# A change to a kernel

A Trainium2 kernel in raw Bass. Each change is traced through the code before it is run; then its result is given, and at the end why.

## The inputs

From the reference program:

~~~python
D_MODEL = 2048
BATCH = 1
SEQ = 256
DEPTH = 1
GRID_W = 64
WIN_R = 8
WIN_C = 16
ATTN_HEADS = 8
HEAD_DIM = 128
D_ATTN = ATTN_HEADS * HEAD_DIM
D_CONV = D_MODEL // 2
CONV_WIDTH = 31
CONV_PAD = CONV_WIDTH // 2
D_FF = -(-8 * D_MODEL // (3 * 256)) * 256
EPS = 1e-6
IN_SPLITS = [D_ATTN, D_ATTN, D_ATTN, D_CONV, D_CONV, D_MODEL, D_MODEL]
N_IN = sum(IN_SPLITS)
DEPTH_2 = 2
SB_HEADS = 8
SB_HEAD_DIM = 128
SB_WIDTH = SB_HEADS * SB_HEAD_DIM
POOL_WINDOWS = (2, 4, 8, 16)
POOL_GROUPS = len(POOL_WINDOWS)
POOL_WIDTH = D_MODEL - SB_WIDTH
POOL_GROUP_DIM = POOL_WIDTH // POOL_GROUPS
MIX_WIDTH = SB_WIDTH + POOL_WIDTH
EVEN_IN = 4 * SB_WIDTH + 2 * POOL_WIDTH
BLOCK_Q = 128
RWKV_HEAD_DIM = 64
RWKV_HEADS = D_MODEL // RWKV_HEAD_DIM
DECAY_LORA = 96
ICLR_LORA = 96
GN_EPS = 64e-5
L2_EPS = 1e-12
LN_EPS = 1e-5
DEEPNORM_ALPHA = (2 * DEPTH_2) ** 0.25
DEEPNORM_BETA = (8 * DEPTH_2) ** -0.25
N_EVEN = (DEPTH_2 + 1) // 2
N_ODD = DEPTH_2 // 2
_drawn_inputs = setup_inputs
def setup_inputs(seed=0):
    out = dict(first_inputs(seed))
    for name, value in second_inputs(seed + 1).items():
        if name != "x":
            out[name + "_2"] = value
    return out
def setup_inputs(seed=0):
    import zlib
    import numpy as np
    out = dict(_drawn_inputs(seed))
    spreads = {}
    factors = {'conv_ln_b': 3.09,
     'od_w1_2': 8.0,
     'od_w2_2': 8.0,
     'od_a0_2': 7.508,
     'od_k_k_2': 30.801,
     'od_k_a_2': 5.575,
     'od_gn_w_2': 6.726,
     'od_gn_b_2': 25.154}
    for name, (base, spread) in spreads.items():
        noise = np.random.default_rng([zlib.crc32(name.encode()), seed]).standard_normal(out[name].shape)
        drawn = base * np.exp(spread * noise) if base else spread * noise
        out[name] = __import__('jax').numpy.asarray(drawn.astype(out[name].dtype))
    for name, factor in factors.items():
        out[name] = (out[name] * factor).astype(out[name].dtype)
    return out
~~~

## The kernel

This version passes the check below. Parts that the changes do not touch are left out, as marked.

~~~python
from contextlib import ExitStack
import numpy as np
import concourse.bass as bass
from concourse import mybir
F32 = mybir.dt.float32
F32R = mybir.dt.float32r
ALU = mybir.AluOpType
ACT = mybir.ActivationFunctionType
AX = mybir.AxisListType
P = 128
NT = 256
DM = 2048
DT = 16
# ... lines 14 to 21 left out
RING = 4
RAW = 3
# ... lines 24 to 27 left out
for _n, _w in (("g_pre", 16), ("g_post", 16), ("b_dw", 8), ("cln_g", 8), ("cln_b", 8),
# ... lines 29 to 31 left out
    VEC[_n] = (_at, _w)
# ... lines 33 to 36 left out
for _n, _w in (("amask", 64), ("causal", 128), ("ncausal", 128), ("suffix", 128), ("ident", 128), ("ones", 128),
               ("heads", 128), ("reset", 256), ("nlow", 64), ("strict", 64),
               ("incl", 64), ("eps", 4)):
    CST[_n] = (_at, _w)
    _at += _w
NCST = _at
WEIGHTS = {"w_in": (2048, 9216), "w_attn_o": (1024, 2048), "w_conv_o": (1024, 2048), "w_out": (2048, 2048),
           "w_gate_up": (2048, 11264), "w_down": (5632, 2048), "ev_w_in": (2048, 6144),
           "ev_w_out": (2048, 2048), "w_r": (2048, 2048), "w_k": (2048, 2048), "w_v": (2048, 2048),
           "w_g": (2048, 2048), "w_o": (2048, 2048)}
ORDER = [("w_in", [6, 8, 7, 9, 0, 2, 4, 1, 3, 5] + list(range(10, 18))), ("w_attn_o", list(range(4))),
         ("w_conv_o", list(range(4))), ("w_out", list(range(4))),
         ("w_gate_up", [s + 11 * g for s in range(11) for g in range(2)]),
         ("w_down", list(range(4))), ("ev_w_in", [0, 2, 4, 6, 1, 3, 5, 7, 8, 9, 10, 11]),
         ("ev_w_out", list(range(4))), ("w_k", list(range(4))), ("w_r", list(range(4))),
# ... lines 52 to 58 stand in the diff
    U0[_n], N0[_n] = len(UNITS), len(SLABS)
    _kus = WEIGHTS[_n][0] // 512
    _half = [h for s in _ss for h in (2 * s, 2 * s + 1)]
    if _n == "w_gate_up":
        _half = [h + 22 * g for h in range(22) for g in range(2)]
    for _i in range(0, len(_half), 2):
        _m = len(SLABS)
        SLABS += [(_n, _half[_i]), (_n, _half[_i + 1])]
        if _i // 2 in BY_TURNS.get(_n, ()):
            UNITS += [(_m + h, k) for k in range(_kus) for h in range(2)]
        else:
            UNITS += [(_m + h, k) for h in range(2) for k in range(_kus)]
    U1[_n] = len(UNITS)
NU = len(UNITS)
KUS = {_n: WEIGHTS[_n][0] // 512 for _n in U0}
ENDS = {u: n for u, (n, k) in enumerate(UNITS) if k == KUS[SLABS[n][0]] - 1}
END = {n: u for u, n in ENDS.items()}
SOLO = range(N0["w_g"], N0["w_g"] + 8)
PAIR = [0 if n in SOLO[:7] else n % 2 for n in range(len(SLABS))]
HALF_V = N0["w_v"] + 4
def is_whole(n):
    return SLABS[n][0] in WHOLE and n < HALF_V
def _evacuations():
    out, c = [], {"ev": 0, "eva": 0}
    for n, (name, _) in enumerate(SLABS):
        key = "eva" if is_whole(n) and name != "w_r" else "ev"
        c[key] += 1
# ... lines 86 to 94 stand in the diff
    NTH.append(_c)
    _c += not is_whole(_m)
W0, WS, W1 = U0["w_k"], U0["w_v"] + 16, U1["w_v"]
MORE_RAW = 2
def _landings():
    held, uses, out = [-1] * (RAW + MORE_RAW), [0] * (RAW + MORE_RAW), []
    for u, (n, _) in enumerate(UNITS):
        if is_whole(n):
            continue
        more = U0["w_out"] <= u < U1["w_down"]
# ... lines 105 to 109 left out
LANDING = _landings()
OPEN = U1["w_g"] - 6
# ... lines 112 to 130 left out
SLOT, PRIOR, SPLIT = _slots()
# ... lines 132 to 192 left out
BASE, STATE, OUTS, BONUS, NORMED = _counts_of_chains()
# ... lines 194 to 209 left out
    for task, first, units, n in rows:
# ... lines 211 to 222 left out
POST = {"p1": 0, "p2": 1}
# ... lines 224 to 231 left out
def build_block(nc, d, out):
    ctx = ExitStack()
    with ctx:
# ... lines 235 to 245 left out
        ctx.enter_context(nc.sbuf_tensor("fence", [P, (limit - base) // 4], F32))
# ... lines 247 to 269 left out
        wH = [at(f"wH{i}", ring0 + 4096 * (RAW + i), [P, 4, 256], F32R) for i in range(RING)]
        wL = [at(f"wL{i}", ring0 + 4096 * (RAW + RING + i), [P, 4, 256], F32R) for i in range(RING)]
        dw = [at(f"dw{i}", ring0 + 4096 * (RAW + RING * (i % 2) + i // 2), [P, 4, 256]) for i in range(2 * RING)]
        GP = [ctx.enter_context(nc.psum_tensor(f"GP{i}", [P, 2, 2, 256], F32))[:] for i in range(2)]
        SB = [ctx.enter_context(nc.psum_tensor(f"SB{i}", [P, 512], F32))[:] for i in range(4)]
        x = blk("x", 0, 0, [P, DT, NT])
        def both(name, b, n, apart=1):
# ... lines 277 to 295 left out
        f1 = blk("f1", 7, 0, [P, DT, NT])
        sq1 = blk("sq1", 4, 0, [P, 4, NT])
        sum1 = blk("sum1", 4, 4096, [P, 2, NT])
# ... lines 299 to 306 left out
        f2 = blk("f2", 1, 0, [P, DT, NT])
        sq3 = blk("sq3", 2, 0, [P, 4, NT])
        sum3 = blk("sum3", 2, 4096, [P, 2, NT])
# ... lines 310 to 344 left out
        X = blk("X", 7, 0, [P, 64, 64])
# ... lines 346 to 370 left out
        for pa, pb, pc in places:
            sets.append(dict(
                M34=pa[:, 0:512].rearrange("p (j h t) -> p j h t", j=4, h=2),
                M2=pa[:, 512:1024].rearrange("p (j h t) -> p j h t", j=4, h=2),
                BK=pb[:, 0:512].rearrange("p (j s) -> p j s", j=4),
                UV=pb[:, 512:1024].rearrange("p (j h t) -> p j h t", j=4, h=2),
# ... lines 377 to 385 left out
        def turns_behind(u):
            t0 = 8 * (u - U0["w_g"])
            return [3 * ((t + 1) * ROUNDS // 32 - t * ROUNDS // 32) for t in range(t0, t0 + 8)]
        def turn_at(u):
            return 3 * (8 * (u - U0["w_g"]) * ROUNDS // 32)
        def two(n, h):
            return GP[PAIR[n]][:, :, h]
        def tile_range(u, first):
            return range(min(2 * u + 5, DT + 1) if u else first, min(2 * u + 7, DT + 1))
        def sync_program(e):
# ... lines 396 to 399 left out
            for i, (n, ku) in enumerate(UNITS):
# ... lines 401 to 404 left out
                else:
                    m = NTH[i]
                    k, _, prior = LANDING[m]
# ... lines 408 to 425 left out
        def scalar_program(e):
            def split(u):
                for i in range(SPLIT[u - 1] if u else 0, SPLIT[u]):
# ... lines 429 to 431 left out
                    k, uses, _ = LANDING[m]
# ... lines 433 to 455 left out
            def stream(name, empty=None, tiles=None, turn=None, late=None):
                for u in range(U0[name], U1[name]):
                    if u not in WITHIN and U0[name] not in EARLY and u not in GATED:
                        split(u)
                    if tiles and u < U0[name] + 9:
                        tiles(u - U0[name])
                    elif U0[name] in EARLY:
                        split(u)
                    if turn:
                        before_last = turn_at(u) + sum(turns_behind(u)[:7])
                        if u in ENDS and before_last - 1 in NORM_TURNS:
                            before_last -= 1
                        for t in range(turn_at(u), before_last):
                            turn(t)
                    if u in ENDS:
                        n = ENDS[u]
                        empty(n, SLABS[n][1], n - N0[name])
                    if turn:
                        for t in range(before_last, turn_at(u + 1)):
                            turn(t)
                    if late and u in ENDS:
                        late(ENDS[u], ENDS[u] - N0[name])
                    side(u)
            def emptied(n):
                key, count = EMPTIED[n]
                e.wait_ge(s[key], count)
            def low(n, o):
                e.wait_ge(s["unit"], END[n] + 1)
                e.copy(o, two(n, 1)).then_inc(s["lh"], 1)
# ... lines 485 to 565 left out
            def empty_ao(n, sl, j):
                if j > 1:
                    e.wait_ge(s["aw"], j - 1)
                low(n, sc[j % 2])
            def empty_conv(n, sl, j):
# ... lines 571 to 574 left out
                low(n, sc[j % 2])
                split(END[n])
                e.wait_ge(s["mg"], j + 1)
                e.copy(mH[:, 2 * j:2 * j + 2, :], ga[:, 2 * j:2 * j + 2, :]).then_inc(s["mh"], 1)
            def empty_post(fb, sqb, total, key):
                def empty(n, sl, j):
# ... lines 581 to 588 stand in the diff
                    e.activation(to, o, ACT.Square).then_inc(s["p_sq"], 1)
                return empty
            def inverse_root(o, i, eps, scale, done, count):
                e.activation(o, i, ACT.Ln, bias=C("eps")[:, eps:eps + 1], scale=scale).then_inc(s[done], 1)
                e.wait_ge(s[done], count + 1)
                e.activation(o, o, ACT.Exp, scale=-0.5).then_inc(s[done], 1)
            def post_rt(key):
                e.wait_ge(s["p_st"], 2 * POST[key] + 2)
                inverse_root(rsA, SB[0][:, 0:256], 0, 1.0 / DM, "p_rt", 2 * POST[key])
            def u2_tile(i):
                if i < DT:
                    if i == 0:
                        e.wait_ge(s["unit"], U1["w_out"])
# ... lines 602 to 639 left out
            def x_tile(i):
                if i < DT:
                    if i == 0:
                        e.wait_ge(s["unit"], U1["w_down"])
# ... lines 644 to 691 left out
            def empty_ln(key, y, part):
                def empty(n, sl, j):
                    if key == "l2" and j == 0:
                        for k in range(3):
# ... lines 696 to 704 stand in the diff
                e.wait_ge(s[key + "_st"], 1)
                e.activation(rsA, SB[0][:, 0:256], ACT.Copy, scale=1.0 / (0.75 * DM)).then_inc(s[key + "_m"], 1)
                yield
                for q in range(3):
                    e.wait_ge(s[key + "_y"], q + 2)
                    e.activation(sqb[:, 4 * q:4 * q + 4, :], y[:, 4 * q:4 * q + 4, :], ACT.Square).then_inc(s[key + "_sq"], 1)
                    yield
                e.wait_ge(s[key + "_s"], 7)
                e.activation(sqb[:, 12:14, :], y[:, 12:14, :], ACT.Square).then_inc(s[key + "_sq"], 1)
# ... lines 714 to 720 stand in the diff
                e.wait_ge(s[key + "_t"], 2)
                inverse_root(rsB, rsB, 1, 1.0, key + "_m", 2)
            def norm_pair(key, which, i, y, outx, done):
                e.wait_ge(s[key + "_u"], NORMED_BY["times", i // 2])
# ... lines 725 to 733 left out
            def mix(m, which, to, free):
                if free:
                    e.wait_ge(s["unit"], free)
# ... lines 737 to 747 left out
            def halves():
                for r in range(9):
                    if r < 8:
                        e.wait_ge(s["unit"], W1 - 8 + 2 * (r // 2) + 2)
# ... lines 752 to 854 left out
            def job(k, n, c, g):
                t_ = sets[k]
                p0, a0, _, _ = BASE[k][n]
# ... lines 858 to 875 left out
            def norm(k, n, c, h):
                p0, a0, d0, _ = BASE[k][n]
# ... lines 878 to 891 left out
            def turn(t):
                if t < len(TURNS) and TURNS[t] is not None:
                    next(chains[TURNS[t]])
# ... lines 895 to 916 left out
            stream("w_gate_up", empty_gu, around_split("w_gate_up", u2_tile, 1))
# ... lines 918 to 920 left out
            stream("ev_w_in", empty_ev, around_split("ev_w_in", x_tile, 0))
# ... lines 922 to 934 left out
        def vector_program(e):
            def tt(o, a, b, op):
                return e.tensor_tensor(o, a, b, op)
# ... lines 938 to 962 left out
            def stream(name, empty, tiles=None, turn=None, behind=None):
                for u in range(U0[name], U1[name]):
                    if u not in WITHIN and U0[name] not in EARLY and u not in GATED:
                        split(u)
                    if tiles and u < U0[name] + 9:
                        tiles(u - U0[name])
                    elif U0[name] in EARLY:
                        split(u)
                    if turn:
                        before_last = turn_at(u) + sum(turns_behind(u)[:7])
                        for t in range(turn_at(u), before_last):
                            turn(t)
                    if u in ENDS:
                        n = ENDS[u]
                        empty(n, SLABS[n][1], n - N0[name])
                    if turn:
                        for t in range(before_last, before_last + turns_behind(u)[7]):
                            turn(t)
                    if behind and u - 1 in ENDS and ENDS[u - 1] >= N0[name]:
                        behind(ENDS[u - 1] - N0[name])
                    side(u)
            def emptied(n):
                key, count = EMPTIED[n]
                e.wait_ge(s[key], count)
            def high(n, o):
                e.wait_ge(s["lh"], HALVED[n])
                tt(o, two(n, 0), o, ALU.add).then_inc(s["ev"], 1)
# ... lines 990 to 1033 left out
            def conv():
                o_ = VEC["w_dw"][0]
                for j in range(8):
# ... lines 1037 to 1039 left out
                    for tap in range(1, 31):
                        e.wait_ge(s["cv"], 31 * j + tap)
                        stt(acc[:, j, :], z[:, j, tap:tap + 256], vec[:, o_ + j * 31 + tap:o_ + j * 31 + tap + 1],
                            acc[:, j, :], ALU.mult, ALU.add).then_inc(s["cv"], 1)
# ... lines 1044 to 1046 left out
                tt(csq[:, 0:4, :], acc[:, 0:4, :], acc[:, 4:8, :], ALU.add).then_inc(s["cv"], 1)
                e.wait_ge(s["cv"], 249)
                tt(csq[:, 0:2, :], csq[:, 0:2, :], csq[:, 2:4, :], ALU.add).then_inc(s["cv"], 1)
                yield
            def attention(hh):
# ... lines 1052 to 1056 left out
                for h in range(4 * hh, 4 * hh + 4):
# ... lines 1058 to 1062 left out
                    for tk in range(2):
                        bb = bias[:, h, 2 - 2 * tk:6 - 2 * tk, :].rearrange("p r c -> p (r c)")
                        stt(s_[:, tk, :], b[:, tk * 256:tk * 256 + 256], SCALE, bb, ALU.mult, ALU.add).then_inc(s["at_dve"], 1)
# ... lines 1066 to 1082 left out
            def conv_norm():
# ... lines 1084 to 1088 left out
                tt(csq[:, 0:4, :], csq[:, 0:4, :], csq[:, 4:8, :], ALU.add).then_inc(s["cv"], 1)
                e.wait_ge(s["cv"], 251)
                tt(csq[:, 0:2, :], csq[:, 0:2, :], csq[:, 2:4, :], ALU.add).then_inc(s["cv"], 1)
# ... lines 1092 to 1103 left out
            def empty_ao(n, sl, j):
                q = slice(2 * j, 2 * j + 2)
                high(n, sc[j % 2])
                emptied(n)
                e.wait_ge(s["ga"], 4 + j + 1)
                tt(ga[:, q, :], ga[:, q, :], sc[j % 2], ALU.mult).then_inc(s["aw"], 1)
            def empty_conv(n, sl, j):
                q = slice(2 * j, 2 * j + 2)
                high(n, sc[j % 2])
                emptied(n)
                e.wait_ge(s["ga"], 13 + j)
                tt(gq(j), gq(j), sc[j % 2], ALU.mult).then_inc(s["aw"], 1)
                e.wait_ge(s["aw"], 8 + j + 1)
                tt(ga[:, q, :], ga[:, q, :], gq(j), ALU.add).then_inc(s["mg"], 1)
                split(END[n])
                e.wait_ge(s["mh"], j + 1)
# ... lines 1120 to 1126 stand in the diff
                    if 0 < j < 7:
                        e.wait_ge(s["p_sq"], 8 * POST[key] + j + 1)
                        if j > 1:
                            e.wait_ge(s["sq_sum"], SUMMED[key] + j - 1)
# ... lines 1131 to 1136 stand in the diff
                e.wait_ge(s["p_f"], 16 * POST[key] + i + 1)
                tt(x[:, i, :], x[:, i, :], fb[:, i, :], ALU.add).then_inc(s[done], 1)
            def u2_tile(i):
                if i < DT:
                    post_tile(i, f1, "g_post", "p1", "h1")
# ... lines 1142 to 1145 left out
            def scale2():
                for _ in range(8):
# ... lines 1148 to 1154 left out
            def empty_gu(n, sl, j):
                high(n, (hf if j % 2 else sgf)[:, 2 * (j // 2 % 2):2 * (j // 2 % 2) + 2, :])
# ... lines 1157 to 1187 left out
            def sticks(hh):
# ... lines 1189 to 1193 left out
                for h in range(4 * hh, 4 * hh + 4):
# ... lines 1195 to 1200 left out
                    tt(l_, l_, st2, ALU.add).then_inc(s["sk_dve"], 1)
# ... lines 1202 to 1212 left out
                    for c in (0, 256):
                        tt(a_[:, c:c + P], a_[:, c:c + P], C("ncausal"), ALU.add).then_inc(s["sk_dve"], 1)
# ... lines 1215 to 1222 left out
            def pool_windows():
# ... lines 1224 to 1227 left out
                for g in range(4):
# ... lines 1229 to 1231 left out
                    for j in range(g + 1):
                        k = 1 << j
                        e.wait_ge(s["pw"], n)
                        tt(pw[j % 2][:, :, 16:272], src[:, :, 16:272], src[:, :, 16 - k:272 - k], ALU.add).then_inc(s["pw"], 1)
# ... lines 1236 to 1264 left out
            def empty_ln(key, y, outx, part, total):
                def empty(n, sl, j):
                    q = slice(2 * j, 2 * j + 2)
                    if j < 6:
                        high(n, y[:, q, :])
                        emptied(n)
                        if key == "l2" and j % 2 == 0:
                            e.wait_ge(s["xb"], 16 * (j // 2 + 1))
                        stt(y[:, q, :], outx[:, q, :], ALPHA, y[:, q, :], ALU.mult, ALU.add).then_inc(s[key + "_s"], 1)
                        if j:
                            e.wait_ge(s[key + "_s"], j + 1)
# ... lines 1276 to 1281 stand in the diff
                        tt(y[:, q, :], y[:, q, :], two(n, 0), ALU.add).then_inc(s["ev"], 1)
                        emptied(n)
                        tt(y[:, q, :], y[:, q, :], part, ALU.add).then_inc(s[key + "_s"], 1)
                return empty
            def centre(key, y, outx, sqb):
                e.wait_ge(s[key + "_m"], 1)
                if key == "l2":
                    e.wait_ge(s["xb"], 64)
                stt(y[:, 12:16, :], outx[:, 12:16, :], ALPHA, rep(rsA, 4), ALU.mult, ALU.subtract).then_inc(s[key + "_y"], 1)
                yield
                e.wait_ge(s[key + "_s"], 6)
# ... lines 1293 to 1296 left out
                for q in (1, 2):
# ... lines 1298 to 1300 left out
                    tt(sqb[:, 0:4, :], sqb[:, 0:4, :], sqb[:, 4 * q:4 * q + 4, :], ALU.add).then_inc(s["y_sum"], 1)
                e.wait_ge(s["y_sum"], SUMMED[key] + 7)
                tt(sqb[:, 0:2, :], sqb[:, 0:2, :], sqb[:, 2:4, :], ALU.add).then_inc(s["y_sum"], 1)
# ... lines 1304 to 1327 left out
            def rest(m, which, p, to):
                for i in (2 * p, 2 * p + 1):
                    e.wait_ge(s["part"], 16 * m + i + 1)
                    stt(to[:, i, 1:256], x[:, i, 0:255], V("mu", 16 * which + i), to[:, i, 1:256],
                        ALU.mult, ALU.add).then_inc(s["mixd"], 1)
# ... lines 1333 to 1336 left out
            def parts_v():
                for q in range(4):
                    qs = slice(4 * q, 4 * q + 4)
                    e.wait_ge(s["unit"], WS - 4 + q + 1)
# ... lines 1341 to 1350 left out
            def zero():
                e.wait_ge(s["unit"], W1 - 4)
# ... lines 1353 to 1461 left out
            def job(k, n, c, g):
                t_ = sets[k]
                p0, _, d0, _ = BASE[k][n]
# ... lines 1465 to 1477 left out
                if c < 3:
# ... lines 1479 to 1481 left out
                    if c:
                        tt(q, q, pt, ALU.add).then_inc(s[f"jd{k}"], 1)
# ... lines 1484 to 1488 left out
            def norm(k, n, c, h):
                p0, a0, d0, _ = BASE[k][n]
# ... lines 1491 to 1493 left out
                stt(o_, banks[k][0].rearrange("p (j t) -> p j t", j=8), -1.0 / 64, o_, ALU.mult, ALU.add).then_inc(s[f"jd{k}"], 1)
# ... lines 1495 to 1501 left out
                tt(o_, o_, V("gn_b", 8 * h, 8).unsqueeze(2).to_broadcast([P, 8, 64]), ALU.add).then_inc(s[f"jd{k}"], 1)
# ... lines 1503 to 1505 left out
                tt(o_, o_, vv[:, es, cs], ALU.add).then_inc(s[f"jd{k}"], 1)
# ... lines 1507 to 1510 left out
            def turn(t):
                if t < len(TURNS) and TURNS[t] is not None:
                    next(chains[TURNS[t]])
# ... lines 1514 to 1531 left out
            tasks = {"scale1": scale1(), "bias": bias_task(), "conv": conv(), "attention0": attention(0),
                     "attention1": attention(1), "conv_norm": conv_norm(), "scale2": scale2(), "sticks0": sticks(0),
                     "sticks1": sticks(1), "pool_windows": pool_windows(), "pool_mix": pool_mix(),
                     "centre1": centre("l1", y1, x, sq4), "centre2": centre("l2", y2, x2, sq5),
                     "mix1": mix(1, 0, xr), "mix2": mix(2, 3, xk), "mix3": mix(3, 5, xr), "parts_v": parts_v(),
                     "halves": halves(), "zero": zero(), "lora1": lora1(), "kk": kk(), "decay": decay(), "solve": solve(), "gate": gate()}
            chains = [chain(k) for k in range(3)]
            for i in range(5):
                u_tile(i)
            stream("w_in", empty_in, lambda u: [u_tile(i) for i in tile_range(u, 5)])
            stream("w_attn_o", empty_ao)
            stream("w_conv_o", empty_conv)
            stream("w_out", empty_post(f1), behind=squares(sq1, sum1, "p1"))
            split(U0["w_gate_up"])
            post_rs("p1")
            u2_tile(0)
            stream("w_gate_up", empty_gu, ahead_of_split("w_gate_up", u2_tile, 1))
            stream("w_down", empty_post(f2), behind=squares(sq3, sum3, "p2"))
            split(U0["ev_w_in"])
            post_rs("p2")
            stream("ev_w_in", empty_ev, ahead_of_split("ev_w_in", x_tile, 0))
            stream("ev_w_out", empty_ln("l1", y1, x, wp[0], ysum1))
            ts(omu, V("mu", 0, 96), -1.0, 1.0, ALU.mult, ALU.add).then_inc(s["omu"], 1)
            norm_head("l1", y1)
            for p in norm_steps("l1", y1):
# ... lines 1557 to 1562 left out
            e.wait_ge(s["unit"], W1)
# ... lines 1564 to 1566 left out
            stream("w_g", empty_g, turn=turn)
            stream("w_o", empty_ln("l2", y2, x2, stage, ysum2))
            norm_head("l2", y2)
            for _ in norm_steps("l2", y2):
                pass
        def gpsimd_program(e):
# ... lines 1573 to 1576 left out
            def stream(name, empty=None, tiles=None, turn=None):
                for u in range(U0[name], U1[name]):
                    if tiles and u < U0[name] + 9:
                        tiles(u - U0[name])
                    if turn:
                        for t in range(turn_at(u), turn_at(u) + sum(turns_behind(u))):
                            turn(t)
                    if u in ENDS and empty:
                        n = ENDS[u]
                        empty(n, n - N0[name])
                    side(u)
# ... lines 1588 to 1653 left out
            def job(k, n, c, g):
                p0, _, _, g0 = BASE[k][n]
# ... lines 1656 to 1658 left out
                else:
                    e.wait_ge(s["ev"], EMPTIED[N0["w_r"] + 7][1])
                    e.wait_ge(s["zero"], 6)
                e.tensor_tensor(t_["U0"], rh[:, ps_, cs], ka[:, 16 * g + c:16 * g + 16:4, :], ALU.mult).then_inc(s[f"jg{k}"], 1)
                e.wait_ge(s[f"jg{k}"], g0 + 1)
                e.tensor_tensor(t_["U0"], t_["U0"], V("r_k", 4 * g, 4).unsqueeze(2).to_broadcast([P, 4, 64]),
                                ALU.mult).then_inc(s[f"jg{k}"], 1)
# ... lines 1666 to 1681 left out
            def turn(t):
                if t < len(TURNS) and TURNS[t] is not None:
                    next(chains[TURNS[t]])
# ... lines 1685 to 1689 left out
            e.wait_ge(s["unit"], U1["w_down"])
# ... lines 1691 to 1693 left out
            e.wait_ge(s["unit"], U1["ev_w_out"])
# ... lines 1695 to 1703 left out
            for q, later in enumerate((1, 4, 9, 14)):
                e.wait_ge(s["unit"], U0["w_o"] + later)
                if q:
                    e.wait_ge(s["xb"], 16 * q)
                e.dma_start(x2[:, 4 * q:4 * q + 4, :], x_dram[:, 4 * q:4 * q + 4, :]).then_inc(s["xb"], 16)
        def tensor_program(e):
            def mm(o, l, r, start, stop):
                return e.matmul(o, l, r, start=start, stop=stop, skip_group_check=True)
# ... lines 1712 to 1714 left out
            def stat(o, tiles, start, stop):
                for i, t_ in enumerate(tiles):
                    ins = mm(o, C("ones"), t_, start and i == 0, stop and i == len(tiles) - 1)
                return ins
            def side(u):
                for task in PLAN[u]:
                    if task in tasks:
                        next(tasks[task], None)
            def emptied(n):
                key, count = EMPTIED[n]
# ... lines 1725 to 1732 stand in the diff
                        e.wait_ge(s["jd2"], BASE[2][-1][2])
# ... lines 1734 to 1770 stand in the diff
                if behind:
                    if name not in ("ev_w_out", "w_o"):
                        kept_busy(4, cst, SB[3])
                    for n in (last - 2, last - 1):
                        if END[n] > U1[name] - 3:
                            behind(n - first)
            def stream_whole(name, x_, ready, slabs=8):
                for u in range(U0[name], U0[name] + slabs * KUS[name]):
                    n, ku = UNITS[u]
                    if ku == 0:
                        emptied(max(m for m in range(n) if PAIR[m] == PAIR[n]))
                    if u % 2 == 0:
                        e.wait_ge(s[f"dr{(u - W0) // 2 % 4}"], 64 * ((u - W0) // 8 + 1))
                    for k in range(4):
                        kt = 4 * ku + k
                        if n == N0[name]:
                            ready(kt)
                        for c in range(2):
                            ins = mm(GP[PAIR[n]][:, c, 0, :], dw[(u - W0) % 8][:, k, c * P:(c + 1) * P], x_[:, kt, :],
                                     kt == 0, kt == DT - 1)
                    ins.then_inc(s["unit"], 1)
                    side(u)
            def ready_in(sem, first=0):
                def ready(kt):
                    e.wait_ge(s[sem], first + kt + 1)
# ... lines 1796 to 1799 left out
            def scale(x_, psum, first, late):
# ... lines 1801 to 1803 left out
                for q in range(4):
                    if q == 0:
                        e.wait_ge(s["cst"], 16)
                    e.wait_ge(s["sq"], first + q + 1)
# ... lines 1808 to 1811 left out
            def attention(hh):
                e.wait_ge(s["val"], 20 if hh else 14)
                for tk in range(2):
# ... lines 1815 to 1817 left out
                    for j in range(4):
                        ins = turned(SB[2 + tk][:, j * P:(j + 1) * P], vF[:, 4 * hh + j, tk * P:(tk + 1) * P])
                    ins.then_inc(s["at_vt"], 1)
# ... lines 1821 to 1823 left out
                for h in range(4 * hh, 4 * hh + 4):
# ... lines 1825 to 1827 left out
                    for tk in range(2):
                        ins = mm(b[:, tk * 256:tk * 256 + 256], qk[:, h, tk * P:(tk + 1) * P], qk[:, 8 + h, :], True, True)
                    ins.then_inc(s["at_pe"], 1)
# ... lines 1831 to 1836 left out
                    for kt in range(2):
                        for tk in range(2):
                            ins = turned(SB[2][:, kt * 256 + tk * P:kt * 256 + tk * P + P], s_[:, tk, kt * P:(kt + 1) * P])
                    ins.then_inc(s["at_pe"], 1)
# ... lines 1841 to 1845 left out
                    for kt in range(2):
                        ins = mm(SB[3][:, 0:256], vT[:, kt, h * P:(h + 1) * P], pT[:, kt, :], kt == 0, kt == 1)
# ... lines 1848 to 1860 left out
            def post_stat(sqb, total, key):
                def behind(j):
# ... lines 1863 to 1865 left out
                    if j == 7:
                        e.wait_ge(s["p_sq"], 8 * POST[key] + 8)
                        stat(SB[0][:, 0:256], [sqb[:, 2 + i, :] for i in range(2)], False, True).then_inc(s["p_st"], 1)
                return behind
            def sticks(hh):
                emptied(N0["ev_w_in"] + (13 if hh else 5))
                for tk in range(2):
# ... lines 1873 to 1876 left out
                    for j in range(4):
                        ins = turned(SB[tk][:, j * P:(j + 1) * P], v2F[:, 4 * hh + j, tk * P:(tk + 1) * P])
                    ins.then_inc(s["sk_vt"], 1)
# ... lines 1880 to 1882 left out
                for h in range(4 * hh, 4 * hh + 4):
# ... lines 1884 to 1888 left out
                    mm(b[:, 256:384], qk2[:, 8 + h, P:256], qk2[:, h, P:256], True, True).then_inc(s["sk_pe"], 1)
# ... lines 1890 to 1896 left out
                    mm(sf[:, 256:384], C("suffix"), l_[:, 256:384], True, True).then_inc(s["sk_pe"], 1)
# ... lines 1898 to 1902 left out
                    mm(o_[:, P:256], v2T[:, 1, h * P:(h + 1) * P], a_[:, 256:384], False, True).then_inc(s["sk_pe"], 1)
                    yield
            def pool_mix():
                yield
                for g in range(4):
# ... lines 1908 to 1912 left out
                    for m in range(2):
                        for kt in range(2):
                            ins = mm(b[:, 256 * m:256 * m + 256], wp[g % 2][:, kt, m * P:(m + 1) * P],
                                     pu[:, 2 * g + kt, 16:272], kt == 0, kt == 1)
                    ins.then_inc(s["pp"], 1)
                    yield
                    yield
            def ln_sum(key, total):
                def behind(j):
# ... lines 1922 to 1924 left out
                return behind
            def centre(key, y, sqb):
                for _ in range(6):
                    yield
                e.wait_ge(s["y_sum"], SUMMED[key] + 8)
                stat(SB[1][:, 0:256], [sqb[:, i, :] for i in range(2)], True, False).then_inc(s[key + "_q"], 1)
                e.wait_ge(s[key + "_m"], 1)
                e.wait_ge(s[key + "_s"], 7)
# ... lines 1933 to 1939 stand in the diff
                e.wait_ge(s[key + "_sq"], 5)
                stat(SB[1][:, 0:256], [sqb[:, 14 + i, :] for i in range(2)], False, True).then_inc(s[key + "_q"], 1)
            def lora1():
                yield
                yield
                for t in range(16):
                    for n in (2 * t, 2 * t + 1):
# ... lines 1947 to 1950 left out
                        mm(SB[2 * j][0:96, 0:256], lw[j][0][:, i, :], lm[n % 4], i == 0, i == 15).then_inc(s["lo_pe"], 1)
                    yield
            def lora2():
                for j in range(2):
                    e.wait_ge(s["lo_h"], j + 1)
                    for i in range(0, DT, 2):
# ... lines 1957 to 1960 left out
                        for k in range(2):
                            ins = mm(b[:, 256 * k:256 * k + 256], lw[j][1][:, (i + k) * P:(i + k + 1) * P],
                                     stage[0:96, j, :], True, True)
                        ins.then_inc(s["lo_b"], 1)
                        yield
            def kk():
                for q in range(4):
                    yield
                    e.wait_ge(s["kk_a"], 5 * q + 5)
                    for m in range(2):
# ... lines 1971 to 1974 left out
                        mm(SB[2 * m], C("heads"), fl(TQ[0][:, 2 * m:2 * m + 2, :]), True, True).then_inc(s["kk_pe"], 1)
                    yield
                    yield
            def solve():
                for i in range(8):
# ... lines 1980 to 1985 left out
                    for u in range(8 * i, 8 * i + 8):
                        for h in range(2):
                            ins = mm(b[half(h), 64 * (u % 8):64 * (u % 8) + 64],
                                     al[half(h), u // 4, 64 * (u % 4):64 * (u % 4) + 64], be[half(h), u, :], True, True)
                    ins.then_inc(s["sv_pe"], 1)
# ... lines 1991 to 1996 left out
                for i in range(4):
# ... lines 1998 to 2000 left out
                    for u in range(16):
                        for h in range(2):
                            r = slice(64 * h + 32, 64 * h + 64)
                            ins = mm(b[64 * h:64 * h + 32, 32 * u:32 * u + 32], X[r, 16 * i + u, 0:32],
                                     X[r, 16 * i + u, 32:64], True, True)
                    ins.then_inc(s["sv_pe"], 1)
# ... lines 2007 to 2011 left out
                    for u in range(16):
                        for h in range(2):
                            r = slice(64 * h, 64 * h + 32)
                            ins = mm(b[r, 32 * u:32 * u + 32], T11[r, 16 * i + u, :], z_[r, u, :], True, True)
# ... lines 2016 to 2018 left out
            def job(k, n, c, g):
# ... lines 2020 to 2030 left out
                for j in range(4):
                    for h, b in enumerate((b0, b1)):
                        ins = mm(b.rearrange("p (w j t) -> p w j t", w=2, j=4)[:, :, j, :],
# ... lines 2034 to 2037 left out
                for j in range(4):
                    ins = turned(b0[:, P * j:P * j + P], both_[:, 4 * (4 * g + j) + c, :])
# ... lines 2040 to 2045 left out
                for j in range(4):
                    v_ = v0 + 256 * (4 * g + j) + 64 * c
                    ins = turned(b1[:, P * j:P * j + P], vflat[:, v_ - 64:v_ + 64])
# ... lines 2049 to 2060 left out
                for j in range(4):
                    for h in range(2):
                        ins = mm(b1[half(h), 64 * j:64 * j + 64], M2[:, j, h, :], UV[:, j, h, :], j == 0 and not c, True)
# ... lines 2064 to 2067 left out
                for j in range(4):
                    for h, b in enumerate((b0, b1)):
                        ins = mm(b[0:64, 64 * j:64 * j + 64], X[half(h), 16 * g + 4 * j + c, :], U0_[half(h), j, :], True, True)
# ... lines 2071 to 2077 left out
                for j in range(4):
                    for h in range(2):
                        ins = mm(b0[half(h), 64 * j:64 * j + 64], UV[:, j, h, :], M34[:, j, h, :], j == 0 and not c, True)
                ins.then_inc(jp, 1)
                if c < 3:
                    for j in range(4):
                        for h in range(2):
                            ins = mm(b1[half(h), 64 * j:64 * j + 64], BK[:, j, 64 * h:64 * h + 64], UV[:, j, h, :], True, True)
                    ins.then_inc(jp, 1)
                yield
            def norm(k, n, c, h):
                _, a0, d0, _ = BASE[k][n]
# ... lines 2090 to 2104 left out
            def turn(t):
                if t == 0:
                    e.wait_ge(s["ev"], EMPTIED[N0["w_r"] + 7][1])
                    e.wait_ge(s["sv_dve"], 27)
                    emptied(N0["w_v"] + 7)
                if t < len(TURNS) and TURNS[t] is not None:
                    next(chains[TURNS[t]])
            def ready_fours(sem, first):
                def ready(kt):
                    if kt % 4 == 0:
                        e.wait_ge(s[sem], first + kt // 4 + 1)
# ... lines 2116 to 2118 left out
            def ready_pairs(sem):
                def ready(kt):
                    if kt % 2 == 0:
                        e.wait_ge(s[sem], kt // 2 + 1)
# ... lines 2123 to 2163 left out
        def _(e):
# ... lines 2165 to 2194 left out
    col, key = i[:, None] % 64, np.arange(64)[None, :]
# ... lines 2196 to 2258 left out
~~~

## The check

Each version is built for the chip and then run in the instruction-level simulator with its race detector on. The run must end, and the outputs must be finite and agree with the reference within bounds. A version can fail by a data race, a semaphore race, a deadlock, NaN or inf, wrong values, a read of memory that it has not written, or a refusal by the build. The simulator fills memory that was never written with NaN and refuses most reads of bytes that still belong to an earlier tile.

## Change 1, to the kernel above

~~~diff
--- before.py
+++ after.py
@@ -52,7 +52,6 @@
          ("w_v", list(range(4))), ("w_g", list(range(4))), ("w_o", list(range(4)))]
 BY_TURNS = {"w_in": (0,), "w_out": (0,), "w_gate_up": (0,), "ev_w_in": (0,), "ev_w_out": (0,), "w_k": (0,),
             "w_v": (3,), "w_o": (0,)}
-TILE_TURNS = ("w_gate_up", "ev_w_in", "w_o")
 WHOLE = ("w_k", "w_r", "w_v")
 UNITS, SLABS, U0, N0, U1 = [], [], {}, {}, {}
 for _n, _ss in ORDER:
@@ -86,9 +85,11 @@
         out.append((key, c[key]))
     return out
 EMPTIED = _evacuations()
+LAST = {"p1": N0["w_out"] + 7, "p2": N0["w_down"] + 7, "l1": N0["ev_w_out"] + 7, "l2": N0["w_o"] + 7}
+ONE_SUM = set(LAST.values())
 HALVED, _c = [], 0
 for _n in range(len(SLABS)):
-    _c += not is_whole(_n)
+    _c += not is_whole(_n) and _n not in ONE_SUM
     HALVED.append(_c)
 NTH, _c = [], 0
 for _m, _ in UNITS:
@@ -581,8 +582,12 @@
                     if j == 7:
                         e.preload_act_table_set("natural_log_exp_and_others")
                     o = fb[:, 2 * j:2 * j + 2, :]
-                    low(n, o)
-                    emptied(n)
+                    if n in ONE_SUM:
+                        o = two(n, 0)
+                        e.wait_ge(s["unit"], END[n] + 1)
+                    else:
+                        low(n, o)
+                        emptied(n)
                     if j > 2:
                         e.wait_ge(s["sq_sum"], SUMMED[key] + j - 2)
                     to = sqb[:, 2 * (j % 2):2 * (j % 2) + 2, :] if j else total
@@ -696,9 +701,7 @@
                             e.wait_ge(s[f"jp{k}"], BASE[k][-1][0])
                     if j < 6:
                         low(n, y[:, 2 * j:2 * j + 2, :])
-                    else:
-                        if j == 7:
-                            e.wait_ge(s[key + "_s"], 7)
+                    elif j == 6:
                         low(n, part)
                 return empty
             def centre(key, y, sqb):
@@ -714,7 +717,7 @@
                 yield
             def norm_head(key, y, sqb):
                 e.preload_act_table_set("natural_log_exp_and_others")
-                e.wait_ge(s[key + "_s"], 8)
+                emptied(LAST[key])
                 e.activation(sqb[:, 14:16, :], y[:, 14:16, :], ACT.Square).then_inc(s[key + "_sq"], 1)
                 e.wait_ge(s[key + "_st"], 3)
                 e.activation(rsU, SB[0][:, 0:256], ACT.Copy, scale=1.0 / DM).then_inc(s[key + "_m"], 1)
@@ -1120,7 +1123,11 @@
                 tt(mL[:, q, :], ga[:, q, :], mH[:, q, :].bitcast(F32), ALU.subtract).then_inc(s["ml"], 1)
             def empty_post(fb):
                 def empty(n, sl, j):
-                    high(n, fb[:, 2 * j:2 * j + 2, :])
+                    if n in ONE_SUM:
+                        e.wait_ge(s["unit"], END[n] + 1)
+                        e.tensor_copy(fb[:, 2 * j:2 * j + 2, :], two(n, 0)).then_inc(s["ev"], 1)
+                    else:
+                        high(n, fb[:, 2 * j:2 * j + 2, :])
                 return empty
             def squares(sqb, total, key):
                 def behind(j):
@@ -1131,6 +1138,7 @@
                         tt(total, total, sqb[:, 2 * (j % 2):2 * (j % 2) + 2, :], ALU.add).then_inc(s["sq_sum"], 1)
                 return behind
             def post_rs(key):
+                emptied(LAST[key])
                 e.wait_ge(s["p_rt"], 2 * POST[key] + 2)
             def post_tile(i, fb, gname, key, done):
                 stt(fb[:, i, :], fb[:, i, :], V(gname, i), rsA, ALU.mult, ALU.mult).then_inc(s["p_f"], 1)
@@ -1276,6 +1284,9 @@
                             if j > 1:
                                 e.wait_ge(s["y_sum"], SUMMED[key] + j - 1)
                             tt(total, total if j > 1 else y[:, 0:2, :], y[:, q, :], ALU.add).then_inc(s["y_sum"], 1)
+                    elif n in ONE_SUM:
+                        e.wait_ge(s["unit"], END[n] + 1)
+                        tt(y[:, q, :], y[:, q, :], two(n, 0), ALU.add).then_inc(s["ev"], 1)
                     else:
                         e.wait_ge(s[key + "_y"], 1)
                         e.wait_ge(s["lh"], HALVED[n])
@@ -1725,8 +1736,9 @@
                 e.wait_ge(s[key], count)
             def stream(name, xb, ready, turn=None, behind=None, start=0):
                 first, last = N0[name] + start, N0[name] + WEIGHTS[name][1] // 256
-                def weights_of(u):
+                for u in range(U0[name] + start * KUS[name], U1[name]):
                     n, ku = UNITS[u]
+                    ps = GP[PAIR[n]]
                     before = [m for m in range(n) if PAIR[m] == PAIR[n]]
                     if ku == 0 and n == N0["w_g"] + 7:
                         e.wait_ge(s["ja2"], BASE[2][-1][1])
@@ -1734,37 +1746,28 @@
                     elif ku == 0 and before:
                         emptied(before[-1])
                     e.wait_ge(s["lo"], NTH[u] + 1)
-                def tile_of(u, k, behind_tile, t):
-                    n, ku = UNITS[u]
-                    ps, kt = GP[PAIR[n]], 4 * ku + k
-                    if n == first:
-                        ready(kt)
-                    for c in range(2):
-                        l = wL[SLOT[u]][:, k, c * P:(c + 1) * P]
-                        mm(ps[:, c, 0, :], l, xb[:, 0, kt, :], kt == 0, False)
-                    for c in range(2):
-                        h = wH[SLOT[u]][:, k, c * P:(c + 1) * P]
-                        ins = mm(ps[:, c], h, xb[:, :, kt, :], False, kt == 4 * KUS[name] - 1)
-                        if k == 3 and c == 1:
-                            ins.then_inc(s["unit"], 1)
-                        if turn:
-                            for _ in range(behind_tile[2 * k + c]):
-                                turn(t)
-                                t += 1
-                    return t
-                for u in range(U0[name] + start * KUS[name], U1[name]):
-                    paired = name in TILE_TURNS and u < U0[name] + 2 * KUS[name] - 2
-                    if paired and u % 2 == U0[name] % 2:
-                        for k in range(4):
-                            for v in (u, u + 1):
-                                if k == 0:
-                                    weights_of(v)
-                                tile_of(v, k, None, 0)
-                    elif not paired:
-                        weights_of(u)
-                        t, behind_tile = turn_at(u) if turn else 0, turns_behind(u) if turn else None
-                        for k in range(4):
-                            t = tile_of(u, k, behind_tile, t)
+                    behind_tile = turns_behind(u) if turn else None
+                    t = turn_at(u) if turn else 0
+                    for k in range(4):
+                        kt = 4 * ku + k
+                        if n == first:
+                            ready(kt)
+                        for c in range(2):
+                            l = wL[SLOT[u]][:, k, c * P:(c + 1) * P]
+                            mm(ps[:, c, 0, :], l, xb[:, 0, kt, :], kt == 0, False)
+                        for c in range(2):
+                            h = wH[SLOT[u]][:, k, c * P:(c + 1) * P]
+                            if n in ONE_SUM:
+                                mm(ps[:, c, 0, :], h, xb[:, 0, kt, :], False, False)
+                                ins = mm(ps[:, c, 0, :], h, xb[:, 1, kt, :], False, kt == 4 * KUS[name] - 1)
+                            else:
+                                ins = mm(ps[:, c], h, xb[:, :, kt, :], False, kt == 4 * KUS[name] - 1)
+                            if k == 3 and c == 1:
+                                ins.then_inc(s["unit"], 1)
+                            if turn:
+                                for _ in range(behind_tile[2 * k + c]):
+                                    turn(t)
+                                    t += 1
                     if behind and u - 2 in ENDS and ENDS[u - 2] >= first:
                         behind(ENDS[u - 2] - first)
                     side(u)
@@ -1933,7 +1936,7 @@
                 stat(SB[0][:, 0:256], [y[:, 12 + i, :] for i in range(2)], True, False).then_inc(s[key + "_st"], 1)
                 yield
             def norm_head(key, y, sqb):
-                e.wait_ge(s[key + "_s"], 8)
+                emptied(LAST[key])
                 stat(SB[0][:, 0:256], [y[:, 14 + i, :] for i in range(2)], False, True).then_inc(s[key + "_st"], 1)
                 e.wait_ge(s[key + "_sq"], 4)
                 stat(SB[1][:, 0:256], [sqb[:, 12 + i, :] for i in range(2)], False, False).then_inc(s[key + "_q"], 1)
~~~

### Trace

1. Hunks in order.
 - TILE_TURNS is removed.
 - LAST and ONE_SUM are added (slab 7 of w_out, w_down, ev_w_out, w_o), and HALVED skips those slabs.
 - Scalar `empty_post` squares `two(n, 0)` in PSUM for them, without `low` and `emptied`.
 - Scalar `empty_ln` drops slab 7.
 - Scalar `norm_head` waits `emptied(LAST[key])` instead of `_s` 8.
 - Vector `empty_post` uses `tensor_copy` out of `two(n, 0)`.
 - Vector `post_rs` gains `emptied`.
 - Vector `empty_ln` gains a branch that adds PSUM into y.
 - The Tensor `stream` loses pairing and puts the xb[:, 1] product into half 0.
 - Tensor `norm_head` waits `emptied`.

2. PSUM sums. GP is `[P, 2, 2, 256]` F32, 4096 bytes, so each c is one 2 KiB bank and h picks 1 KiB of it. For slab w_out+7 at kt = 0 the first matmul, `mm(ps[:, c, 0, :], l, xb[:, 0, kt, :], kt == 0, False)`, clears the bank's bits and overwrites half 0. The two H products then add to the same columns. A middle kt = 7 adds three products, and kt = 15 stops on the xb[:, 1] one. Could another group's start in that bank clear the bits? Each c has its own bank and one group. The value is L·xH + H·xH + H·xL, the same as the old halves summed. `unit` is raised once, at k == 3, c == 1, on the last matmul of the unit.

3. Counts of `lh` and `ev`. For w_out slabs 0 to 6, `low` raises `lh` once each and HALVED rises by 7; slab 7 adds neither. The w_gate_up slab 0 wait is therefore one above that of w_out+6, matching its `low`. In l1 and l2, `elif j == 6` calls `low` and slab 7 does not. `ev` is raised once by Vector for slab 7 (tensor_copy or tt), as `_evacuations` counts. Both counts agree.

4. The `_s` semaphore. Slabs 0 to 6 give 7. The old eighth increment is gone, and the printed waits for 8, in Scalar and Tensor `norm_head`, are replaced by `emptied(LAST[key])`. Remaining printed waits ask at most 7. Vector's own `norm_head` is left out, so nothing is claimed about it.

5. Vector slab 7 in `empty_ln`: `tt(y[:, q, :], y[:, q, :], two(n, 0), ALU.add)` reads y[:, 14:16], written by `centre` with `_y` raised to 1. Is a completion wait there? Slab 6 ran `e.wait_ge(s[key + "_y"], 1)` earlier on this queue, and that wait still holds. The tt has one PSUM input and one SBUF input, which is legal. Scalar no longer writes `part` a second time, so its removed wait for `_s` 7 protected nothing that remains.

6. Readers of the new results. Scalar Square of y[:, 14:16] and Tensor `stat` of it come after `ev`, which that tt raises. Vector's `post_tile` reads fb[:, 14:16] after `emptied(LAST[key])` in `post_rs`, a real completion wait for the tensor_copy; the Trainium skill's vector page says the DRAIN alone does not make such a read safe. That one is covered.

7. Could GP[1] be overwritten while Scalar still squares it? Tensor's `emptied(before[-1])` sees only Vector's `ev`. The first later matmul into GP[1] is in w_gate_up. Before it, the end of w_out's stream calls `behind(7)`, holding `e.wait_ge(s["p_sq"], 8 * POST[key] + 8)`. The eighth `p_sq` is raised by that very Square. w_down to ev_w_in has the same line with POST 1, count 16. No write-after-read fault.

8. Scalar against Vector on the same slab. Scalar: `o = two(n, 0)`, `e.wait_ge(s["unit"], END[n] + 1)`, then the Square. Vector: `e.wait_ge(s["unit"], END[n] + 1)`, then `e.tensor_copy(fb[:, 2 * j:2 * j + 2, :], two(n, 0))`. Both are released by one increment of `unit`, and both read the same two banks over 128 partitions and the same 512 columns. Before the change, Vector's `high` waited `lh`, raised by Scalar's copy, and Scalar's Square read fb in SBUF after `emptied(n)`. So at most one of them was in the bank.
 Does another wait separate them? Scalar also waits `sq_sum` at SUMMED + 5, which comes from Vector's squares of slab 6 or earlier and says nothing about this tensor_copy. Vector's `ev` for slab 7 is not awaited by Scalar, and Vector does not wait `p_sq` 8 before the copy. The two reads are unordered. The Trainium skill's PSUM page states that two engines in one bank × quadrant at once raise PSUM_COLLISION, ScalarE-read with VectorE-read included, and that the readers mostly get wrong data.

9. Removed pairing. Old units u and u+1 interleaved by k; now u finishes, then u+1. Could that deadlock? Unit 0 needs `lo` 1 and tiles 0 to 3; unit 1, slab 1 with ku 0, needs only its weights; unit 2 needs tiles 4 to 7. Each unit needs no more than before, and `unit` u rises no later. Under BY_TURNS slab 1 always follows the same ku of slab 0, so `ready` for the first slab still covers it. `side(u)` now runs before unit u+1's matmuls; PLAN is left out, so its tasks cannot be fully checked. No cycle shows in the printed lines.

10. Operands. Square from PSUM to SBUF on Scalar and tensor_copy from PSUM to SBUF on Vector are legal. `xb[:, 1, kt, :]` is 256 columns into a 256-column output. `emptied` is defined in all three programs that call it, and EMPTIED exists before LAST uses N0.

11. Weighing. Counts, accumulation, reuse of GP and the y and fb reads close on printed lines. What stays open is step 8: at the end of w_out, and again of w_down, Scalar and Vector are freed by the same event onto the same PSUM banks. With both waiting for the last matmul, overlap is likely, w_out's slab being first. Two reads do not corrupt each other by data dependence, so a detector that looks only for pairs with a write would let the version through, which leaves real doubt. On the chip's bank rule the forecast is a PSUM bank conflict.

Verdict before the run: it fails with a data race (chance of passing: 49 in 100).

### Result

The version failed with a data race.

~~~text
PsumBankConflict: PSUM bank conflict (core 0): Activation READ(GP1) and the earlier DVE READ(GP1) both use PSUM bank 2, partitions 0-31, and nothing orders them: the earlier instruction is DVE instruction #699 and engine Activation is only synchronized with DVE instructions through #695.
Prior Instruction I-8197 : DVE TensorCopy wait:S[s_unit]>=208 out=[dt.float32@f1_94_set+3584:[[4096, 128], [1, 512]]] in=[dt.float32@GP1_set:[[1024, 128], [512, 2], [1, 256]]]  update:S[s_ev]++1
Current Instruction I-4117 : ACT Activation wait:S[s_sq_sum]>=5 out=[dt.float32@sq1_95_set+512:[[1024, 128], [1, 512]]] in=[dt.float32@GP1_set:[[1024, 128], [512, 2], [1, 256]], 0, 1, 0] func=ActivationFunctionType.Square  update:S[s_p_sq]++1
~~~

## Trying a fix

Step 8 found it: DVE #699, the TensorCopy from GP1, and Activation's Square share bank 2; Activation's synchronization with DVE ends at #695. The Square needs `emptied(n)` first, for both `empty_post` streams. It is the smaller place, since step 7's `p_sq` wait still protects GP1's reuse.

~~~diff
--- before.py
+++ after.py
@@ -585,4 +585,5 @@
                     if n in ONE_SUM:
                         o = two(n, 0)
+                        emptied(n)
                         e.wait_ge(s["unit"], END[n] + 1)
                     else:
~~~

Scalar's Square now follows the completed copy out of GP1, in w_out and w_down alike. Vector's copy waits only for `unit`, so no cycle arises, and no count changes. In `empty_ln`, slab 7 is read from PSUM by Vector alone. The remaining risk is a fault hidden behind the first: the removed pairing moves `side(u)`, whose PLAN is left out, and Vector's own `norm_head` is not printed. Passing is likely. Chance of passing: 85 in 100.

The patched version passed the check.

The run confirms that the added wait orders the two reads of GP1, and that no second fault showed under this check; the patched version was not run on a chip. It cures the fault. It gives up the overlap that the change opened between the Square and the copy, but keeps the Square reading PSUM. Vector's copy waiting for `p_sq` at `8 * POST[key] + 8` is another place.

## Why change 1 failed

The rule comes from the message and from the Trainium skill's PSUM page: two engines in one bank × quadrant collide, two reads included. Before the change, `high` waited for Scalar's `low` through `lh`, and the Square read `fb` in SBUF after `emptied(n)`, so the engines took turns in the bank. A chip can meet the fault too: where the two reads overlap, the page reports an error status and mostly wrong data (this kernel not run there).

The trace in hindsight. The forecast was right, and by the real cause. Step 8 decided it, and step 7 holds for the reuse of GP1. Step 11 raises one doubt that is true as a conditional but does not apply to this checker: "a detector that looks only for pairs with a write would let the version through"; this checker reports READ against READ. Step 9 left `side(u)` open because PLAN is left out, and step 4 left Vector's `norm_head` open; the patched version passes with those lines as they are. Step 9 is wrong in two details that do not change the outcome. In the streams that were paired, a slab's first unit does not need "only its weights": at `ku == 0` it also waits in `emptied(before[-1])`. The wait for `lo` there is at `NTH[u] + 1`, which counts from the start of the kernel, so unit 0 of such a stream does not wait for `lo` 1.

To carry over. When a change puts accesses of two different engines into one PSUM bank × quadrant, check that completion waits order them, even where both only read and even where their columns differ.
